# A change to a kernel

A Trainium2 kernel in Tile for eight cores. Each change is traced through the code before it is run; then its result is given, and at the end why.

## The inputs

From the reference program:

~~~python
D_MODEL = 1024
BATCH = 1
SEQ = 256
DEPTH = 2
N_META = 16
D_CONV = D_MODEL // 2
CONV_WIDTH = 3
D_ATTN = D_MODEL - D_CONV
ATTN_HEAD_DIM = 64
N_ATTN_HEADS = D_ATTN // (2 * ATTN_HEAD_DIM)
QK_W = N_ATTN_HEADS * 2 * ATTN_HEAD_DIM
V_W = N_ATTN_HEADS * 2 * ATTN_HEAD_DIM
D_IN = 3 * D_CONV + 2 * QK_W + V_W
ROPE_THETA = 10000.0
Q_BLOCK = 128
D_FF_DENSE = 2816
N_EXPERTS = 8
TOP_K = 2
D_FF_EXPERT = 3584
N_DENSE_LAYERS = (DEPTH + 1) // 2
N_MOE_LAYERS = DEPTH // 2
LN_EPS = 1e-5
RMS_EPS = 1e-5
DEEPNORM_ALPHA = (2 * DEPTH) ** 0.25
DEEPNORM_BETA = (8 * DEPTH) ** -0.25
kernel_name = 'hybrid_conv_diffattn_deepnorm_moe'
_drawn_inputs = setup_float32
def setup_float32(seed: int = 0) -> dict:
    key = jax.random.key(0)
    ks = jax.random.split(key, 26)
    f32 = jnp.float32
    def nrm(k, shape, s):
        return jax.random.normal(k, shape, f32) * s
    def gain(k, shape):
        return 1.0 + 0.01 * jax.random.normal(k, shape, f32)
    return {
        'x': nrm(ks[0], (BATCH, SEQ, D_MODEL), 1.0),
        'meta_tokens': nrm(ks[1], (N_META, D_MODEL), 1.0),
        'ln_emb_g': gain(ks[2], (D_MODEL,)),
        'ln_emb_b': nrm(ks[3], (D_MODEL,), 0.01),
        'w_in': nrm(ks[4], (DEPTH, D_MODEL, D_IN), D_MODEL ** -0.5),
        'conv_w': nrm(ks[5], (DEPTH, CONV_WIDTH, D_CONV), CONV_WIDTH ** -0.5),
        'lambda_q1': nrm(ks[6], (DEPTH, ATTN_HEAD_DIM), 0.1),
        'lambda_k1': nrm(ks[7], (DEPTH, ATTN_HEAD_DIM), 0.1),
        'lambda_q2': nrm(ks[8], (DEPTH, ATTN_HEAD_DIM), 0.1),
        'lambda_k2': nrm(ks[9], (DEPTH, ATTN_HEAD_DIM), 0.1),
        'subln_g': gain(ks[10], (DEPTH, 2 * ATTN_HEAD_DIM)),
        'w_out': nrm(ks[11], (DEPTH, D_MODEL, D_MODEL), D_MODEL ** -0.5 * DEEPNORM_BETA),
        'ln_mix_g': gain(ks[12], (DEPTH, D_MODEL)),
        'ln_mix_b': nrm(ks[13], (DEPTH, D_MODEL), 0.01),
        'ln_ffn_g': gain(ks[14], (DEPTH, D_MODEL)),
        'ln_ffn_b': nrm(ks[15], (DEPTH, D_MODEL), 0.01),
        'w_gate_dense': nrm(ks[16], (N_DENSE_LAYERS, D_MODEL, D_FF_DENSE), D_MODEL ** -0.5),
        'w_up_dense': nrm(ks[17], (N_DENSE_LAYERS, D_MODEL, D_FF_DENSE), D_MODEL ** -0.5),
        'w_down_dense': nrm(ks[18], (N_DENSE_LAYERS, D_FF_DENSE, D_MODEL), D_FF_DENSE ** -0.5 * DEEPNORM_BETA),
        'w_router': nrm(ks[19], (N_MOE_LAYERS, D_MODEL, N_EXPERTS), D_MODEL ** -0.5),
        'w_gate_moe': nrm(ks[20], (N_MOE_LAYERS, N_EXPERTS, D_MODEL, D_FF_EXPERT), D_MODEL ** -0.5),
        'w_up_moe': nrm(ks[21], (N_MOE_LAYERS, N_EXPERTS, D_MODEL, D_FF_EXPERT), D_MODEL ** -0.5),
        'w_down_moe': nrm(ks[22], (N_MOE_LAYERS, N_EXPERTS, D_FF_EXPERT, D_MODEL), D_FF_EXPERT ** -0.5 * DEEPNORM_BETA),
    }
def setup_float32(seed=0):
    import zlib
    import numpy as np
    out = dict(_drawn_inputs(seed))
    spreads = {}
    factors = {'ln_emb_g': 2.888,
     'lambda_q2': 4.388,
     'subln_g': 46.884,
     'ln_mix_g': 2.835,
     'ln_mix_b': 2.772,
     'ln_ffn_g': 2.853,
     'ln_ffn_b': 2.758}
    for name, (base, spread) in spreads.items():
        noise = np.random.default_rng([zlib.crc32(name.encode()), seed]).standard_normal(out[name].shape)
        drawn = base * np.exp(spread * noise) if base else spread * noise
        out[name] = __import__('jax').numpy.asarray(drawn.astype(out[name].dtype))
    for name, factor in factors.items():
        out[name] = (out[name] * factor).astype(out[name].dtype)
    return out
def setup_inputs():
    return {k: jnp.asarray(v).astype(jnp.bfloat16) for k, v in setup_float32(0).items()}
~~~

## The kernel

This version passes the check below.

~~~python
import math
import ml_dtypes
import numpy as np
from concourse import bass, mybir
F32 = mybir.dt.float32
BF = mybir.dt.bfloat16
HF = mybir.dt.float16
I32 = mybir.dt.int32
ALU = mybir.AluOpType
ACTF = mybir.ActivationFunctionType
AX = mybir.AxisListType
NM = 16
T = 272
D = 1024
KT = 8
FF = 352
FE = 3584
NFT = 28
EPS = 1e-5
ALPHA = 4.0 ** 0.25
ENGS = [mybir.EngineType.PE, mybir.EngineType.DVE, mybir.EngineType.Activation, mybir.EngineType.SP]
GROUPS = [list(range(8))]
ALLC = ("core_a", "core_b", "hbm")
def input_shard_spec():
    return {
        "x": (None, ALLC, None),
        "meta_tokens": (ALLC, None),
        "conv_w": (None, None, ("core_a", "core_b")),
        "w_out": (None, None, ALLC),
        "w_gate_dense": (None, None, ALLC),
        "w_up_dense": (None, None, ALLC),
        "w_down_dense": (None, ALLC, None),
        "w_gate_moe": (None, ALLC, None, None),
        "w_up_moe": (None, ALLC, None, None),
        "w_down_moe": (None, ALLC, None, None),
    }
def _tables():
    inv = 1.0 / (10000.0 ** (np.arange(0, 64, 2, dtype=np.float64) / 64))
    pos = np.arange(T, dtype=np.float64)
    ang = np.concatenate([inv, inv])[:, None] * pos[None, :]
    cos = np.tile(np.cos(ang), (2, 1))
    sin = np.tile(np.sin(ang), (2, 1))
    iota = np.tile(np.arange(256, dtype=np.float64)[None, :], (128, 1))
    half, mask = [], []
    for h in range(2):
        qpos = np.concatenate([np.arange(16), 14 + 128 * h + np.arange(130)])
        half.append(np.concatenate([cos[:, qpos] * 0.125, sin[:, qpos] * 0.125], axis=1))
        msk = np.where(np.arange(T)[None, :] <= (16 + 128 * h + np.arange(128))[:, None], 0.0, -1e30)
        mm = np.zeros((128, 16))
        mm[:16] = np.where(np.arange(16)[None, :] <= np.arange(16)[:, None], 0.0, -1e30)
        mask.append(np.concatenate([msk, mm], axis=1))
    hconst = np.stack(half).astype(np.float32)
    mconst = np.stack(mask).astype(ml_dtypes.bfloat16)
    ident = np.eye(128)
    perm = np.zeros((128, 128))
    for m in range(128):
        if m % 64 < 32:
            perm[m + 32, m] = -1.0
        else:
            perm[m - 32, m] = 1.0
    upper = np.triu(np.ones((128, 128)), 1)
    ones = np.ones((128, 128))
    bconst = ident.astype(ml_dtypes.bfloat16)
    sconst = np.concatenate([ones / 1024.0, ident, upper, ones], axis=1).astype(np.float16)
    fconst = np.concatenate([cos, sin, perm, ident, ones / 128.0, iota], axis=1).astype(np.float32)
    return fconst, hconst, mconst, bconst, sconst
def kernel(tc, ins, outs):
    nc = tc.nc
    V, S, P, G, SP = nc.vector, nc.scalar, nc.tensor, nc.gpsimd, nc.sync
    out = outs[0]
    pid = nc.sync.partition_id()
    pidv = nc.vector.partition_id()
    halfv = pidv % 2
    halfs = pid % 2
    grp = pid // 2
    fconst, hconst, mconst, bconst, sconst = _tables()
    fdr = nc.inline_tensor(fconst, name="tab_f")
    hdr = nc.inline_tensor(hconst, name="tab_h")
    mdr = nc.inline_tensor(mconst, name="tab_m")
    bdr = nc.inline_tensor(bconst, name="tab_b")
    sdr = nc.inline_tensor(sconst, name="tab_s")
    import contextlib
    es = contextlib.ExitStack()
    cp = es.enter_context(tc.sbuf_pool(name="consts", bufs=1))
    ap = es.enter_context(tc.sbuf_pool(name="acts", bufs=1))
    mp_ = es.enter_context(tc.sbuf_pool(name="wmoe", bufs=1))
    es1 = contextlib.ExitStack()
    wp = es1.enter_context(tc.sbuf_pool(name="weights", bufs=1))
    fp1 = es1.enter_context(tc.sbuf_pool(name="phase1", bufs=1))
    pp = es.enter_context(tc.psum_pool(name="ps", bufs=1))
    def ps(shape, dtype=F32, tag="b"):
        return pp.tile(shape, dtype, tag=tag, bufs=8, name="ps_" + tag)
    nosync = mybir.DependencyInfo(mybir.DependencyClass.NoSync, mybir.DependencyReason.SCHED_ONLY)
    sync = mybir.DependencyInfo(mybir.DependencyClass.Sync, mybir.DependencyReason.DATA)
    table = dict(load=None, users=[])
    def load_table(name):
        t = S.preload_act_table_set(name)
        for u in table["users"]:
            tc.add_manual_dep(t.ins, u.ins.name, nosync, reason="table")
        table.update(load=t, users=[])
        return t
    def act(out_, in_, func, **kw):
        i = S.activation(out_, in_, func, **kw)
        if table["load"] is not None:
            tc.add_manual_dep(i.ins, table["load"].ins.name, nosync, reason="table")
        table["users"].append(i)
        return i
    def lnexp_table():
        return load_table("natural_log_exp_and_others")
    def silu_table():
        return load_table("silu_and_others")
    lnexp_table()
    manual = contextlib.ExitStack()
    manual.enter_context(tc.manual_schedule(engines={mybir.EngineType.PE, mybir.EngineType.DVE, mybir.EngineType.Activation}))
    xt = fp1.tile([34, D], BF, tag="sm", name="xt")
    identb = cp.tile([128, 128], BF, name="identb")
    SP.dma_start(out=xt[0:2, :], in_=ins["meta_tokens"][:, :])
    SP.dma_start(out=xt[2:34, :], in_=ins["x"][0])
    S.dma_start(out=identb[:], in_=bdr[:, :])
    hcs = cp.tile([128, 4, 128], HF, name="hcs")
    S.dma_start(out=hcs[:], in_=sdr[:].rearrange("p (a b) -> p a b", a=4))
    o1024, ident, upper, ones = (hcs[:, i, :] for i in range(4))
    vr = cp.tile([96, 128], BF, name="vr")
    V.memset(vr[:], 0.0)
    S.dma_start(out=vr[0:8, :], in_=ins["ln_emb_g"].rearrange("(k p) -> k p", p=128))
    S.dma_start(out=vr[8:16, :], in_=ins["ln_emb_b"].rearrange("(k p) -> k p", p=128))
    onesf = cp.tile([128, 128], F32, name="onesf")
    V.memset(onesf[:], 1.0)
    selb = cp.tile([128, 3], HF, name="selb")
    V.memset(selb[:], 0.0)
    epst = cp.tile([128, 1], F32, name="epst")
    V.memset(epst[:], EPS / 256.0)
    epsr = cp.tile([128, 1], F32, name="epsr")
    V.memset(epsr[:], EPS)
    w_in = ins["w_in"]
    def hold(dma, anchor):
        if anchor is not None:
            tc.add_manual_dep(dma.ins, anchor.ins.name, mybir.DependencyInfo(mybir.DependencyClass.Sync, mybir.DependencyReason.DATA), reason="load window")
        return dma
    def new_win(l):
        return wp.tile([128, KT, 768], BF, tag="win", name=f"win{l}")
    def load_win(t, l, which, anchor=None):
        src = w_in[l].rearrange("(k p) e -> p k e", p=128)
        for i in which:
            base = (2048, 1536, 2560, 512, 1024, 0)[i]
            hold(SP.dma_start(out=t[:, :, 128 * i:128 * i + 128], in_=src[:, :, bass.ds(grp * 128 + base, 128)]), anchor)
    def load_wout(l, anchor=None):
        wo = wp.tile([128, 8, 128], BF, tag="wout", name=f"wout{l}")
        hold(SP.dma_start(out=wo[:], in_=ins["w_out"][l].rearrange("(j p) c -> p j c", p=128)), anchor)
        return wo
    win0 = new_win(0)
    load_win(win0, 0, (0,))
    fc = cp.tile([128, 1184], F32, name="fc")
    hc = cp.tile([128, 292], F32, name="hc")
    mk = cp.tile([128, 288], BF, name="mk")
    SP.dma_start(out=fc[:, 0:672], in_=fdr[:, 0:672])
    load_win(win0, 0, (1,))
    SP.dma_start(out=hc[:], in_=hdr[bass.ds(halfs, 1)].rearrange("a p f -> (a p) f"))
    vr2 = cp.tile([64, 128], BF, name="vr2")
    vr3 = cp.tile([16, 128], BF, name="vr3")
    V.memset(vr3[:], 0.0)
    for i, n in enumerate(["lambda_q1", "lambda_q2", "lambda_k1", "lambda_k2"]):
        G.dma_start(out=vr3[2 * i:2 * i + 2, 0:64], in_=ins[n][:, :])
    G.dma_start(out=vr3[8:10, :], in_=ins["subln_g"][:, :])
    G.dma_start(out=vr3[10:16, :], in_=ins["conv_w"].rearrange("l k c -> (l k) c"))
    def load_rest(anchor):
        hold(SP.dma_start(out=mk[:], in_=mdr[bass.ds(halfs, 1)].rearrange("a p f -> (a p) f")), anchor)
        load_win(win0, 0, (2,), anchor)
        for i, n in enumerate(["ln_mix_g", "ln_mix_b", "ln_ffn_g", "ln_ffn_b"]):
            hold(SP.dma_start(out=vr2[16 * i:16 + 16 * i, :], in_=ins[n].rearrange("l (k p) -> (l k) p", p=128)), anchor)
        hold(SP.dma_start(out=fc[:, 672:1184], in_=fdr[:, 672:1184]), anchor)
        load_win(win0, 0, (3, 4, 5), anchor)
    cosk, sink, perm, identf, o128, iota_f = fc[:, 0:272], fc[:, 272:544], fc[:, 544:672], fc[:, 672:800], fc[:, 800:928], fc[:, 928:1184]
    cosq, sinq = hc[:, 0:146], hc[:, 146:292]
    wrt = cp.tile([128, KT, 8], BF, name="wrt")
    wr32 = cp.tile([128, KT, 8], F32, name="wr32")
    wgd = wp.tile([128, KT, FF], BF, name="wgd")
    wud = wp.tile([128, KT, FF], BF, name="wud")
    wdd = wp.tile([128, 3, D], BF, name="wdd")
    def load_ffn(anchor):
        hold(SP.dma_start(out=wgd[:], in_=ins["w_gate_dense"][0].rearrange("(k p) f -> p k f", p=128)), anchor)
        hold(SP.dma_start(out=wud[:], in_=ins["w_up_dense"][0].rearrange("(k p) f -> p k f", p=128)), anchor)
    def load_ffn2(anchor):
        hold(SP.dma_start(out=wdd[:, 0:2, :], in_=ins["w_down_dense"][0, 0:256, :].rearrange("(k p) f -> p k f", p=128)), anchor)
        hold(SP.dma_start(out=wdd[0:96, 2, :], in_=ins["w_down_dense"][0, 256:352, :]), anchor)
    def exchange(*groups):
        shared = [t[:] for _, ts in groups for t in ts]
        with tc.collective(replica_groups=GROUPS, shared_outs=shared, sems=len(groups)) as cc:
            incs = []
            for r, (parts, _) in zip(cc.sems, groups):
                incs.append(sum(cc.remote_dma_broadcast_einops(o, i, remote_sem=r, **k) for o, i, k in parts))
            for r, inc, (_, ts) in zip(cc.sems, incs, groups):
                cc.wait_inc(r, inc, acquire=[t[:] for t in ts])
    def gather_hT(hbs, l):
        pat = dict(repeat="R p k t -> S p k (R t)")
        hTs, groups = [], []
        for i, hb in enumerate(hbs):
            hTs.append([])
            for q in range(2):
                ks = slice(4 * q, 4 * q + 4)
                hT = fp1.tile([128, 4, T], HF, tag=f"hT{i}{q}", name=f"hT{i}{q}_{l}")
                groups.append(([(hT[:, :, 16:272], hb[q][:, :, 2:34], pat), (hT[:, :, 0:16], hb[q][:, :, 0:2], pat)], [hT]))
                hTs[i].append(hT)
        exchange(*groups)
        return hTs
    def warm(n, anchor):
        d = ps([128, 512])
        for _ in range(n):
            mm = P.matmul(d[:], ident, hcs[:].rearrange("p a b -> p (a b)"), start=True, stop=True)
            if anchor is not None:
                tc.add_manual_dep(mm.ins, anchor.ins.name, sync, reason="after")
    def layer_norm(pieces, n, g, b, nm, terms=1, dt=HF, ha=None, dummies=0):
        st = ap.tile([128, KT, 2, 34], HF, tag="st", name="st" + nm)
        s = ap.tile([128, KT, 34], F32, tag="s", name="s" + nm)
        mp, ep = ps([128, n]), ps([128, n])
        for ks, y in pieces:
            for dst in (st[:, ks, 0, 0:n], s[:, ks, 0:n]):
                if ha is None:
                    V.tensor_scalar(dst, y, 0.0625, None, ALU.mult)
                else:
                    V.scalar_tensor_tensor(dst, y, 0.0625, ha[:, ks], ALU.mult, ALU.add)
            act(st[:, ks, 1, 0:n], st[:, ks, 0, 0:n], ACTF.Square)
        for j, dst in ((0, mp), (1, ep)):
            for k in range(KT):
                P.matmul(dst[:], o1024, st[:, k, j, 0:n], start=k == 0, stop=k == KT - 1)
        m2 = ap.tile([128, 3, 34], F32, tag="m2", name="m2" + nm)
        act(m2[:, 0, 0:n], mp[:], ACTF.Square)
        h = ap.tile([128, KT, 34], F32, tag="h", name="h" + nm)
        t1 = ap.tile([128, KT, 34], F32, tag="t1", name="t1" + nm)
        bcm = mp[:].unsqueeze(1).broadcast_to([128, KT, n])
        bcr = m2[:, 1, 0:n].unsqueeze(1).broadcast_to([128, KT, n])
        gf = g.unsqueeze(2).broadcast_to([128, KT, n])
        bf = b.unsqueeze(2).broadcast_to([128, KT, n])
        V.tensor_tensor(t1[:, :, 0:n], s[:, :, 0:n], bcm, ALU.subtract)
        vi = V.tensor_tensor(m2[:, 1, 0:n], ep[:], m2[:, 0, 0:n], ALU.subtract)
        if dummies:
            warm(dummies, vi)
        act(m2[:, 1, 0:n], m2[:, 1, 0:n], ACTF.Ln, bias=epst[:])
        act(m2[:, 1, 0:n], m2[:, 1, 0:n], ACTF.Exp, scale=-0.5)
        V.tensor_tensor(t1[:, :, 0:n], t1[:, :, 0:n], gf, ALU.mult)
        hb = [ap.tile([128, 4, 34], dt, tag=f"hb{q}", name=f"hb{q}{nm}") for q in range(2)]
        kss = [slice(0, 4), slice(4, 8)]
        if terms == 1:
            for q, ks in enumerate(kss):
                V.tensor_tensor(t1[:, ks, 0:n], t1[:, ks, 0:n], bcr[:, ks], ALU.mult)
                V.tensor_tensor(h[:, ks, 0:n], t1[:, ks, 0:n], bf[:, ks], ALU.add)
            for q, ks in enumerate(kss):
                V.tensor_tensor(hb[q][:, :, 0:n], t1[:, ks, 0:n], bf[:, ks], ALU.add)
        else:
            for q, ks in enumerate(kss):
                V.tensor_tensor(t1[:, ks, 0:n], t1[:, ks, 0:n], bcr[:, ks], ALU.mult)
                V.tensor_tensor(hb[q][:, :, 0:n], t1[:, ks, 0:n], bf[:, ks], ALU.add)
        if terms == 0:
            return None, None, h, hb
        hl = [ap.tile([128, 4, 34], dt, tag=f"hl{q}", name=f"hl{q}{nm}") for q in range(2)] if terms == 2 else []
        lo_inst = None
        for q, ks in enumerate(kss if terms == 2 else []):
            V.tensor_tensor(h[:, ks, 0:n], t1[:, ks, 0:n], bf[:, ks], ALU.add)
            lo_inst = V.tensor_tensor(hl[q][:, :, 0:n], h[:, ks, 0:n], hb[q][:, :, 0:n], ALU.subtract)
        nha = ap.tile([128, KT, 34], F32, tag="ha", bufs=2, name="ha" + nm)
        S.mul(nha[:, :, 0:n], h[:, :, 0:n], ALPHA / 16.0)
        return lo_inst, nha, h, [hb, hl]
    xp = ps([128, KT, 34], BF)
    for k in range(KT):
        P.transpose(xp[:, k, :], xt[:, 128 * k:128 * k + 128], identb[0:34, 0:34])
    vec = cp.tile([128, 96], F32, name="vec")
    vps = ps([128, 16], BF)
    P.transpose(vps[:], vr[0:16, :], identb[0:16, 0:16])
    V.tensor_copy(vec[:, 0:16], vps[:])
    lo_inst, ha, h, hb = layer_norm([(slice(0, 8), xp[:])], 34, vec[:, 0:8], vec[:, 8:16], "e", terms=2, dummies=7)
    load_rest(lo_inst)
    def gb(i, l):
        return vec[:, 16 + 32 * i + 8 * l:24 + 32 * i + 8 * l], vec[:, 32 + 32 * i + 8 * l:40 + 32 * i + 8 * l]
    vec3 = cp.tile([128, 16], F32, name="vec3")
    lsc = cp.tile([128, 4], F32, name="lsc")
    lex = cp.tile([128, 4], F32, name="lex")
    nlam = cp.tile([128, 2], F32, name="nlam")
    sg = cp.tile([128, 2], F32, name="sg")
    linit = [0.8 - 0.6 * math.exp(-0.3 * l) for l in range(2)]
    def lambda1():
        vps3 = ps([128, 16], BF)
        P.transpose(vps3[:], vr3[:, :], identb[0:16, 0:16])
        V.tensor_copy(vec3[:], vps3[:])
        V.tensor_tensor(lsc[:], vec3[:, 0:4], vec3[:, 4:8], ALU.mult)
    def lambda2():
        lps = ps([128, 4])
        P.matmul(lps[:], onesf[:], lsc[:], start=True, stop=True)
        act(lex[:], lps[:], ACTF.Exp)
    def lambda3():
        V.tensor_tensor(nlam[:], lex[:, 2:4], lex[:, 0:2], ALU.subtract)
        for l in range(2):
            V.tensor_scalar(nlam[:, l:l + 1], nlam[:, l:l + 1], -linit[l], None, ALU.add)
            V.tensor_scalar(sg[:, l:l + 1], vec3[:, 8 + l:9 + l], 1.0 - linit[l], None, ALU.mult)
    def late():
        vps2 = ps([128, 64], BF)
        P.transpose(vps2[:], vr2[:, :], identb[0:64, 0:64])
        V.tensor_copy(vec[:, 16:80], vps2[:])
    chunk = [mp_.tile([128, 8192], BF, name=f"chunk{c}") for c in range(7)]
    wgc = [t[:, 0:4096].rearrange("p (k f) -> p k f", k=KT) for t in chunk]
    wuc = [t[:, 4096:8192].rearrange("p (k f) -> p k f", k=KT) for t in chunk]
    srcg = ins["w_gate_moe"][0, 0].rearrange("(k p) f -> p k f", p=128)
    srcu = ins["w_up_moe"][0, 0].rearrange("(k p) f -> p k f", p=128)
    srcd = ins["w_down_moe"][0, 0].rearrange("(k p) f -> p k f", p=128)
    moe_chunks = [(w, c, q) for c in range(7) for w in range(2) for q in range(4)]
    def load_moe(n, anchor):
        now = moe_chunks[:n]
        del moe_chunks[:n]
        while now:
            w, c, q = now.pop(0)
            e = q + 1
            if q % 2 == 0 and now and now[0] == (w, c, e):
                now.pop(0)
                e += 1
            dst, src = (wgc, srcg) if w == 0 else (wuc, srcu)
            hold(SP.dma_start(out=dst[c][:, 2 * q:2 * e], in_=src[:, 2 * q:2 * e, 512 * c:512 * c + 512]), anchor)
    def mixer(l, ha, hb, win, loads, after):
        z = l == 0
        q0 = 0 if z else 16
        y0 = 0 if z else 18
        o0 = 0 if z else 16
        def tl(shape, tag, dt=F32, **kw):
            return fp1.tile(shape, dt, tag=tag, name=f"{tag}_{l}", **kw)
        hqs = [[tl([128, 4, 146], f"hq{i}{q}", HF) for q in range(2)] for i in range(2)]
        cv, cy = tl([128, 148], "cv"), tl([128, 146], "cy")
        if z:
            V.memset(cv[:, 0:2], 0.0)
        hTs = gather_hT(hb, f"m{l}")
        def half_tokens(i):
            for q in range(2):
                V.tensor_copy(hqs[i][q][:, :, 16:146], hTs[i][q][:, :, bass.ds(halfv * 128 + 14, 130)])
                if z:
                    S.copy(hqs[i][q][:, :, 0:16], hTs[i][q][:, :, 0:16])
        def proj(dst, w0, xs, lo, steps=range(2 * KT)):
            first = None
            for n_ in steps:
                i, k = divmod(n_, KT)
                mm = P.matmul(dst, win[:, k, w0:w0 + 128], xs[i][k // 4][:, k % 4, lo:], start=n_ == 0, stop=n_ == 2 * KT - 1)
                first = first or mm
            return first
        def vproj(dst, a, steps=range(2 * KT)):
            for n_ in steps:
                i, k = divmod(n_, KT)
                P.matmul(dst, hTs[i][k // 4][:, k % 4, a:a + 128], win[:, k, 256:384], start=n_ == 0, stop=n_ == 2 * KT - 1)
        half_tokens(0)
        kp, qp = ps([128, T]), ps([128, 146])
        first = proj(kp[:], 0, hTs, 0, range(KT))
        wo = load_wout(l, first)
        loads(first)
        proj(qp[:, q0:], 128, hqs, q0, range(KT))
        half_tokens(1)
        proj(kp[:], 0, hTs, 0, range(KT, 2 * KT))
        proj(qp[:, q0:], 128, hqs, q0, range(KT, 2 * KT))
        kx2, kx1, kT = tl([128, T], "k2"), tl([128, T], "k1"), tl([128, T], "kr")
        qx2, qx1, qT = tl([128, 146], "q2"), tl([128, 146], "q1"), tl([128, 146], "qr")
        V.tensor_tensor(kx2[:], kp[:], sink, ALU.mult)
        krp = ps([128, T])
        P.matmul(krp[:], perm, kx2[:], start=True, stop=True)
        V.tensor_tensor(qx2[:, q0:], qp[:, q0:], sinq[:, q0:], ALU.mult)
        vp0 = ps([128, 128])
        vproj(vp0[:], 0, range(4))
        qrp = ps([128, 146])
        P.matmul(qrp[:, q0:], perm, qx2[:, q0:], start=True, stop=True)
        V.tensor_tensor(kx1[:], kp[:], cosk, ALU.mult)
        V.tensor_tensor(qx1[:, q0:], qp[:, q0:], cosq[:, q0:], ALU.mult)
        V.tensor_tensor(kT[:], krp[:], kx1[:], ALU.add)
        V.tensor_tensor(qT[:, q0:], qrp[:, q0:], qx1[:, q0:], ALU.add)
        if z:
            lambda1()
        vproj(vp0[:], 0, range(4, 2 * KT))
        scs = []
        for c in range(2):
            sp_ = ps([128, T])
            P.matmul(sp_[:], identb[:], mk[:, 0:272], start=True, stop=False)
            P.matmul(sp_[:], qT[64 * c:64 * c + 64, 18:146], kT[64 * c:64 * c + 64, :], start=False, stop=True)
            scs.append(sp_)
        smp = []
        if z:
            for c in range(2):
                sp_ = ps([16, 16])
                P.matmul(sp_[:], identb[0:16, 0:16], mk[0:16, 272:288], start=True, stop=False)
                P.matmul(sp_[:], qT[64 * c:64 * c + 64, 0:16], kT[64 * c:64 * c + 64, 0:16], start=False, stop=True)
                smp.append(sp_)
        vb = tl([128, 3, 128], "vb")
        S.copy(vb[:, 0, :], vp0[:])
        if z:
            lambda2()
        vp1 = ps([128, 128])
        vproj(vp1[:], 128)
        pr, nmx, den, rc = tl([128, 2, T], "sm"), tl([128, 2], "nmx"), tl([128, 2], "den"), tl([128, 2], "rc")
        at, ab = (fp1.tile([128, T], F32, tag="f272", bufs=3, name=f"{n}{l}") for n in ("at", "ab"))
        mm8, smm = (tl([16, 8], "mm8"), tl([16, 2, 16], "smm")) if z else (None, None)
        for c in range(2):
            V.tensor_reduce(nmx[:, c:c + 1], scs[c][:], AX.X, ALU.max, negate=True)
            act(pr[:, c, :], scs[c][:], ACTF.Exp, bias=nmx[:, c:c + 1], accum_out=den[:, c:c + 1])
        if z:
            for c in range(2):
                V.tensor_reduce(mm8[:, c:c + 1], smp[c][:], AX.X, ALU.max, negate=True)
                act(smm[:, c, :], smp[c][:], ACTF.Exp, bias=mm8[:, c:c + 1], accum_out=mm8[:, 2 + c:3 + c])
            lambda3()
        V.reciprocal(rc[:, 0:1], den[:, 0:1])
        V.tensor_scalar(at[:], pr[:, 0, :], rc[:, 0:1], None, ALU.mult)
        V.reciprocal(rc[:, 1:2], den[:, 1:2])
        V.tensor_tensor(rc[:, 1:2], rc[:, 1:2], nlam[:, l:l + 1], ALU.mult)
        V.scalar_tensor_tensor(ab[:], pr[:, 1, :], rc[:, 1:2], at[:], ALU.mult, ALU.add)
        S.copy(vb[:, 1, :], vp1[:])
        vq = ps([128, 16])
        for n_ in range(2 * KT):
            i, k = divmod(n_, KT)
            P.matmul(vq[:], win[:, k, 256:384], hTs[i][k // 4][:, k % 4, 256:272], start=n_ == 0, stop=n_ == 2 * KT - 1)
        vqs = tl([128, 16], "vqs")
        S.copy(vqs[:], vq[:])
        cpp = ps([128, 146])
        proj(cpp[:, q0:], 384, hqs, q0, range(8))
        vp2 = ps([16, 128])
        P.transpose(vp2[:], vqs[:], identf)
        S.copy(vb[0:16, 2, :], vp2[:])
        ktl = [(0, 128), (128, 256), (256, 272)]
        aT = tl([128, 3, 128], "aT")
        atp = ps([128, 3, 128], F32)
        for j, (a, b) in enumerate(ktl):
            P.transpose(atp[0:b - a, j, :], ab[:, a:b], identf)
        if z:
            amt, amb, aTm = tl([16, 16], "amt"), tl([16, 16], "amb"), tl([16, 16], "aTm")
            V.reciprocal(mm8[:, 4:6], mm8[:, 2:4])
            V.tensor_tensor(mm8[:, 5:6], mm8[:, 5:6], nlam[0:16, l:l + 1], ALU.mult)
            V.tensor_scalar(amt[:], smm[:, 0, :], mm8[:, 4:5], None, ALU.mult)
            V.scalar_tensor_tensor(amb[:], smm[:, 1, :], mm8[:, 5:6], amt[:], ALU.mult, ALU.add)
            amp = ps([16, 16], F32)
            P.transpose(amp[:], amb[:], identf[0:16, 0:16])
        V.tensor_copy(aT[:, 0:2, :], atp[:, 0:2, :])
        S.copy(aT[0:16, 2, :], atp[0:16, 2, :])
        if z:
            V.tensor_copy(aTm[:], amp[:])
        proj(cpp[:, q0:], 384, hqs, q0, range(8, 16))
        op = ps([128, 144])
        for j, (a, b) in enumerate(ktl):
            P.matmul(op[:, 16:144], vb[0:b - a, j, :], aT[0:b - a, j, :], start=j == 0, stop=j == 2)
        if z:
            P.matmul(op[:, 0:16], vb[0:16, 0, :], aTm[:], start=True, stop=True)
        osq, rs = tl([128, 144], "osq"), tl([128, 144], "rs")
        act(osq[:, o0:], op[:, o0:], ACTF.Square)
        hp = ps([128, 146])
        proj(hp[:, q0:], 512, hqs, q0, range(5))
        rp = ps([128, 144])
        P.matmul(rp[:, o0:], o128, osq[:, o0:], start=True, stop=True)
        act(rs[:, o0:], rp[:, o0:], ACTF.Ln, bias=epsr[:])
        act(rs[:, o0:], rs[:, o0:], ACTF.Exp, scale=-0.5)
        ma = [tl([128, 144], f"ma{i}", HF) for i in range(2)]
        V.scalar_tensor_tensor(rs[:, o0:], op[:, o0:], sg[:, l:l + 1], rs[:, o0:], ALU.mult, ALU.mult)
        proj(hp[:, q0:], 512, hqs, q0, range(5, 16))
        bp = ps([128, 146])
        proj(bp[:, q0:], 640, hqs, q0)
        hh = tl([128, 146], "hh")
        S.copy(hh[:, q0:], hp[:, q0:])
        S.copy(ma[0][:, o0:], rs[:, o0:])
        V.tensor_tensor(cv[:, 2 + q0:148], cpp[:, q0:], hh[:, q0:], ALU.mult)
        V.tensor_tensor(ma[1][:, o0:], rs[:, o0:], ma[0][:, o0:], ALU.subtract)
        cm = [tl([128, 146], f"cm{i}", HF) for i in range(2)]
        cw = [vec3[:, 10 + 3 * l + j:11 + 3 * l + j] for j in range(3)]
        V.tensor_scalar(cy[:, y0:], cv[:, y0:146], cw[0], None, ALU.mult)
        V.scalar_tensor_tensor(cy[:, y0:], cv[:, y0 + 1:147], cw[1], cy[:, y0:], ALU.mult, ALU.add)
        V.scalar_tensor_tensor(cy[:, y0:], cv[:, y0 + 2:148], cw[2], cy[:, y0:], ALU.mult, ALU.add)
        V.tensor_tensor(cy[:, y0:], cy[:, y0:], bp[:, y0:], ALU.mult)
        V.tensor_copy(cm[0][:, y0:], cy[:, y0:])
        conv_done = V.tensor_tensor(cm[1][:, y0:], cy[:, y0:], cm[0][:, y0:], ALU.subtract)
        if z:
            late()
        load_moe(2, conv_done)
        cT = [ap.tile([128, 8, 144], HF, tag=("part", "rv")[i], name=f"cT{i}{l}") for i in range(2)]
        mT = [fp1.tile([128, 8, 144], HF, tag=f"mT{i}", name=f"mT{i}{l}") for i in range(2)]
        pat = dict(repeat="R p t -> S p R t")
        groups = [([(mT[i][:, :, o0:], ma[i][:, o0:], pat)], [mT[i]]) for i in range(2)]
        for i in range(2):
            parts = [(cT[i][:, :, 16:144], cm[i][:, 18:146], pat)]
            if z:
                parts.append((cT[i][:, :, 0:16], cm[i][:, 0:16], pat))
            groups.append((parts, [cT[i]]))
        exchange(*groups)
        yp = ps([128, 256])
        ypm = ps([128, 16]) if l == 0 else None
        if not z:
            V.tensor_copy(wr32[:], wrt[:])
        warm(2, None)
        seq = [(4 + g, mT[i][:, 2 * g:2 * g + 2, 16:144], mT[i][:, 2 * g, 0:16]) for i in range(2) for g in range(4)]
        seq += [(j, cT[i][:, 2 * j:2 * j + 2, 16:144], cT[i][:, 2 * j, 0:16]) for i in range(2) for j in range(4)]
        for n_, (j, xm, xmeta) in enumerate(seq):
            if n_ == 8:
                warm(2, None)
            P.matmul(yp[:], wo[:, j, :], xm, start=n_ == 0, stop=n_ == 15)
            if l == 0:
                P.matmul(ypm[:], wo[:, j, :], xmeta, start=n_ == 0, stop=n_ == 15)
        ysb = fp1.tile([128, T], F32, tag="f272", bufs=3, name=f"ysb{l}")
        after(V.tensor_copy(ysb[:, 16:144], yp[:, 0:128]))
        S.copy(ysb[:, 144:], yp[:, 128:])
        pat = dict(rearrange="R p (S t) -> S p R t")
        n = 34 if l == 0 else 32
        yr = ap.tile([128, 8, 34], F32, tag="yr", name=f"yr{l}")
        parts = [(yr[:, :, 2:34], ysb[:, 16:272], pat)]
        if l == 0:
            S.copy(ysb[:, 0:16], ypm[:])
            parts.append((yr[:, :, 0:2], ysb[:, 0:16], pat))
        exchange((parts, [yr]))
        warm(3, None)
        o = 34 - n
        gg, bb = gb(0, l)
        return layer_norm([(slice(0, 8), yr[:, :, o:34])], n, gg, bb, f"m{l}", terms=2 - l, ha=ha[:, :, o:34], dummies=6 if z else 2)
    def loads0(a):
        load_ffn(a)
        load_moe(2, a)
    def loads01(a):
        load_ffn2(a)
        load_moe(3, a)
    _, ha, h, hb = mixer(0, ha, hb, win0, loads0, loads01)
    silu_table()
    hTs = gather_hT(hb, "f")
    fts = [(0, 128), (128, 256), (256, 352)]
    av = [fp1.tile([128, 3, T], HF, tag=f"mT{t}", name=f"av{t}") for t in range(2)]
    win1 = new_win(1)
    for i, (a, b) in enumerate(fts):
        m = b - a
        gp_, up_ = ps([128, T]), ps([128, T])
        first = None
        for t in range(2):
            for dst, w in ((gp_, wgd), (up_, wud)):
                for k in range(KT):
                    mm = P.matmul(dst[0:m, :], w[:, k, a:b], hTs[t][k // 4][:, k % 4, :], start=k == 0 and t == 0, stop=k == KT - 1 and t == 1)
                    first = first or mm
        if i == 0:
            load_win(win1, 1, range(6), first)
        if i == 1:
            load_moe(8, first)
        if i == 2:
            load_moe(2, first)
        th = fp1.tile([128, T], F32, tag="f272", bufs=3, name="th")
        act(th[0:m], gp_[0:m, :], ACTF.Silu)
        V.tensor_tensor(th[0:m], th[0:m], up_[0:m, :], ALU.mult)
        S.copy(av[0][0:m, i, :], th[0:m])
        V.tensor_tensor(av[1][0:m, i, :], th[0:m], av[0][0:m, i, :], ALU.subtract)
    lnexp_table()
    parts_ = [[fp1.tile([128, 4, T], HF, tag=f"hT{i}{q}", name=f"part{i}{q}") for q in range(2)] for i in range(2)]
    for m0 in range(0, KT, 4):
        dps = [ps([128, T]) for _ in range(4)]
        for n_ in range(6):
            i, t = divmod(n_, 2)
            a, b = fts[i]
            for m in (range(m0, m0 + 4) if n_ < 4 else ()):
                P.matmul(dps[m - m0][:], wdd[0:b - a, i, 128 * m:128 * m + 128], av[t][0:b - a, i, :], start=n_ == 0, stop=False)
        a, b = fts[2]
        for m in range(m0, m0 + 4):
            dp = dps[m - m0]
            for t in range(2):
                mm = P.matmul(dp[:], wdd[0:b - a, 2, 128 * m:128 * m + 128], av[t][0:b - a, 2, :], start=False, stop=t == 1)
            S.copy(parts_[0][m // 4][:, m % 4, :], dp[:])
            last_part = V.tensor_tensor(parts_[1][m // 4][:, m % 4, :], dp[:], parts_[0][m // 4][:, m % 4, :], ALU.subtract)
        if m0 == 0:
            load_moe(2, last_part)
    load_moe(5, last_part)
    warm(5, mm)
    pat = dict(rearrange="R p k (S t) -> S p R k t")
    rvs = [ap.tile([128, 2, 8, 4, 34], HF, tag=t, name=f"rvf{t}") for t in ("part", "rv")]
    groups = []
    for b_ in range(2):
        ks = slice(4 * b_, 4 * b_ + 4)
        parts = []
        for i in range(2):
            parts.append((rvs[b_][:, i, :, :, 2:34], parts_[i][b_][:, :, 16:272], pat))
            parts.append((rvs[b_][:, i, :, :, 0:2], parts_[i][b_][:, :, 0:16], pat))
        groups.append((parts, [rvs[b_]]))
    exchange(*groups)
    pieces = []
    for b_ in range(2):
        sp_ = ps([128, 4, 34])
        for i in range(2):
            for r in range(8):
                P.matmul(sp_[:], ident, rvs[b_][:, i, r], start=r == 0 and i == 0, stop=r == 7 and i == 1)
        pieces.append((slice(4 * b_, 4 * b_ + 4), sp_[:]))
    gg, bb = gb(1, 0)
    _, ha, h, hb = layer_norm(pieces, 34, gg, bb, "f0", terms=2, ha=ha, dummies=7)
    def loads1(a):
        load_moe(14, a)
        hold(SP.dma_start(out=wrt[:], in_=ins["w_router"][0].rearrange("(k p) e -> p k e", p=128)), a)
    _, ha, h, hb = mixer(1, ha, hb, win1, loads1, lambda a: load_moe(6, a))
    es1.close()
    ap2 = es.enter_context(tc.sbuf_pool(name="phase2", bufs=1, reuse_waits="tile"))
    iota = ap2.tile([128, 256], HF, name="iota16")
    G.tensor_scalar(iota[:], iota_f, 1.0, None, ALU.add)
    hb = hb[0]
    arms = [256, 128, 96, 80]
    lp = ps([32, 8])
    for k in range(KT):
        P.matmul(lp[:], h[:, k, 0:32], wr32[:, k, :], start=k == 0, stop=k == KT - 1)
    lg = ap2.tile([32, 8], F32, name="lg")
    V.tensor_copy(lg[:], lp[:])
    tms = []
    for q in range(2):
        tp = ps([32, 4, 128], HF)
        for k in range(4):
            P.transpose(tp[:, k, :], hb[q][:, k, 0:32], ident)
        tm = ap2.tile([32, 512], HF, name=f"tm{q}")
        tm_done = (V.tensor_copy if q else S.copy)(tm[:].rearrange("p (k f) -> p k f", k=4), tp[:])
        tms.append(tm)
    warm(3, None)
    lga = ap2.tile([128, 2, 8], F32, name="lga")
    htms = [ap2.tile([128, 2, 512], HF, name=f"htm{q}") for q in range(2)]
    pat = dict(repeat="R (h t) d -> S (R t) h d", sizes={"h": 2})
    exchange(([(lga[:], lg[:], pat)], [lga]), *[([(htms[q][:], tms[q][:], pat)], [htms[q]]) for q in range(2)])
    load_moe(len(moe_chunks), tm_done)
    m8 = ap2.tile([128, 2, 8], F32, name="m8")
    own = ap2.tile([128, 2], F32, name="own")
    V.tensor_copy(own[:], lga[:, :, bass.ds(pidv, 1)].rearrange("p h o -> p (h o)"))
    for j in range(2):
        V.max(m8[:, j, :], lga[:, j, :])
    V.tensor_tensor(selb[:, 1:3], own[:], m8[:, :, 1], ALU.is_ge)
    tps = ps([128, 1])
    P.matmul(tps[:], ones, selb[:, 1:2], start=True, stop=False)
    P.matmul(tps[:], ones, selb[:, 2:3], start=False, stop=True)
    pps = ps([128, 2])
    P.matmul(pps[:], upper, selb[:, 1:3], start=True, stop=False)
    P.matmul(pps[:], ones, selb[:, 0:2], start=False, stop=True)
    warm(3, None)
    cnt = ap2.tile([128, 1], I32, name="cnt")
    ca = ap2.tile([128, 2], F32, name="ca")
    V.tensor_scalar(ca[:, 0:1], tps[:], float(arms[1]), None, ALU.is_le)
    V.scalar_tensor_tensor(ca[:, 1:2], tps[:], float(arms[2]), ca[:, 0:1], ALU.is_le, ALU.add)
    V.scalar_tensor_tensor(cnt[:], tps[:], float(arms[3]), ca[:, 1:2], ALU.is_le, ALU.add)
    pos = ap2.tile([128, 2], F32, name="pos")
    pos_done = V.scalar_tensor_tensor(pos[:], pps[:], 1.0, selb[:, 1:3], ALU.add, ALU.mult)
    oh = ap2.tile([128, 2, 256], HF, name="oh")
    gm = ap2.tile([128, 2, 256], HF, name="gm")
    for j in range(2):
        V.tensor_scalar(oh[:, j, :], iota[:], pos[:, j:j + 1], None, ALU.is_equal)
    hg = ap2.tile([128, KT, 256], HF, name="hg")
    wd0 = ap2.tile([128, NFT, 256], BF, name="wd0")
    hold(SP.dma_start(out=wd0[:], in_=srcd[:, :, 0:256]), pos_done)
    def gather(c0, c1):
        for q in range(2):
            gp_ = ps([128, 4, c1 - c0])
            for k in range(4):
                for j in range(2):
                    P.matmul(gp_[:, k, :], htms[q][:, j, 128 * k:128 * k + 128], oh[:, j, c0:c1], start=j == 0, stop=j == 1)
            V.tensor_copy(hg[:, 4 * q:4 * q + 2, c0:c1], gp_[:, 0:2, :])
            S.copy(hg[:, 4 * q + 2:4 * q + 4, c0:c1], gp_[:, 2:4, :])
    dl = ap2.tile([128, 2, 2], F32, name="dl")
    gcol = ap2.tile([128, 2], F32, name="gcol")
    V.tensor_tensor(dl[:, 0, :], own[:], m8[:, :, 0], ALU.subtract)
    V.tensor_tensor(dl[:, 1, :], m8[:, :, 1], m8[:, :, 0], ALU.subtract)
    act(dl[:], dl[:], ACTF.Exp)
    nv = nc.values_load(cnt[0:1, 0:1], min_val=0, max_val=3, engines=ENGS)
    gather(0, 128)
    table_inst = silu_table()
    manual.close()
    def gates():
        V.tensor_scalar(gcol[:], dl[:, 1, :], 1.0, None, ALU.add)
        V.reciprocal(gcol[:], gcol[:])
        V.tensor_tensor(gcol[:], gcol[:], dl[:, 0, :], ALU.mult)
        for j in range(2):
            V.tensor_scalar(gm[:, j, :], iota[:], pos[:, j:j + 1], gcol[:, j:j + 1], ALU.is_equal, ALU.mult)
    gT = ap2.tile([128, 2, 8, 2, 16], HF, name="gT")
    aE = ap2.tile([128, NFT, 256], HF, name="aE")
    yE = ap2.tile([128, KT, 256], HF, name="yE")
    yt = ap2.tile([128, 2, D], HF, name="yt")
    sig = ap2.tile([128, 2, 512], F32, name="sig")
    part = ap.tile([128, KT, T], HF, tag="part", name="partm")
    def evac(i, o, x):
        if i % 2:
            S.copy(o, x)
        else:
            V.tensor_copy(o, x)
    def expert(C):
        nb = (C + 127) // 128
        cw = min(C, 128)
        per = 512 // C if C > 64 else 4
        per = min(per, 4)
        if C > 128:
            gather(128, C)
        gates()
        wds = []
        for f0 in range(0, NFT, per):
            gp_, up_ = ps([128, per, C]), ps([128, per, C])
            for dst, wc_ in ((gp_, wgc), (up_, wuc)):
                for f in range(f0, f0 + per):
                    for k in range(KT):
                        P.matmul(dst[:, f - f0, :], wc_[f // 4][:, k, 128 * (f % 4):128 * (f % 4) + 128], hg[:, k, 0:C], start=k == 0, stop=k == KT - 1)
            sg_ = sig[:, (f0 // per) % 2, 0:per * C].rearrange("p (a c) -> p a c", a=per)
            silu_inst = S.activation(sg_, gp_[:], ACTF.Silu)
            tc.add_manual_dep(silu_inst.ins, table_inst.ins.name, nosync, reason="table")
            V.tensor_tensor(aE[:, f0:f0 + per, 0:C], sg_, up_[:], ALU.mult)
        t_ = S.preload_act_table_set("natural_log_exp_and_others")
        tc.add_manual_dep(t_.ins, silu_inst.ins.name, nosync, reason="table")
        for blk in range(nb):
            for j in range(2):
                gtp = ps([128, 128], HF)
                P.transpose(gtp[0:cw, :], gm[:, j, 128 * blk:128 * blk + cw], ident)
                V.tensor_copy(gT[0:cw, blk, :, j, :], gtp[0:cw, :].rearrange("p (r t) -> p r t", r=8))
        for q in range(4):
            if q == 0:
                wds.append(wd0)
                continue
            wd = chunk[q - 1][:, 0:7168].rearrange("p (f c) -> p f c", f=NFT)
            for f0 in range(0, NFT, 7 if q == 3 else NFT):
                f1 = f0 + (7 if q == 3 else NFT)
                SP.dma_start(out=wd[:, f0:f1], in_=srcd[:, f0:f1, 256 * q:256 * q + 256])
            wds.append(wd)
        def back(m):
            ytp = ps([128, nb, 128], HF)
            for blk in range(nb):
                P.transpose(ytp[0:cw, blk, :], yE[:, m, 128 * blk:128 * blk + cw], ident)
            evac(m + 1, yt[0:cw, 0:nb, 128 * m:128 * m + 128], ytp[0:cw])
        def scatter(m):
            fp = ps([128, 256])
            for blk in range(nb):
                P.matmul(fp[:], yt[0:cw, blk, 128 * m:128 * m + 128], gT[0:cw, blk].rearrange("p r h t -> p (r h t)"), start=blk == 0, stop=blk == nb - 1)
            evac(m, part[:, m, 0:256], fp[:])
        def down(m, dp, f0, f1):
            for f in range(f0, f1):
                P.matmul(dp[:], wds[m // 2][:, f, 128 * (m % 2):128 * (m % 2) + 128], aE[:, f, 0:C], start=f == 0, stop=f == NFT - 1)
            if f1 == NFT:
                evac(m, yE[:, m, 0:C], dp[:])
        for m in range(KT - 2):
            down(m, ps([128, C]), 0, NFT)
            if m >= 1:
                back(m - 1)
            if m >= 2:
                scatter(m - 2)
        dps = [ps([128, C]) for _ in range(2)]
        for f0 in range(0, NFT, 7):
            for i in range(2):
                down(6 + i, dps[i], f0, f0 + 7)
            if f0 == 0:
                back(5)
                scatter(4)
            if f0 == 7:
                scatter(5)
        back(6)
        back(7)
        scatter(6)
        scatter(7)
    table.update(load=None, users=[])
    for i in tc.Switch({e: nv for e in ENGS}, len(arms)):
        expert(arms[i])
    rvs = [ap.tile([128, 8, 4, 32], HF, tag="rv", name="rvm0"), ap2.tile([128, 8, 4, 32], HF, name="rvm1")]
    pat = dict(rearrange="R p k (S t) -> S p R k t")
    exchange(*[([(rvs[i][:], part[:, 4 * i:4 * i + 4, 0:256], pat)], [rvs[i]]) for i in range(2)])
    pieces = []
    for i in range(2):
        ks = slice(4 * i, 4 * i + 4)
        sp_ = ps([128, 4, 32])
        for r in range(8):
            P.matmul(sp_[:], ident, rvs[i][:, r], start=r == 0, stop=r == 7)
        pieces.append((ks, sp_[:]))
    gg, bb = gb(1, 1)
    _, _, h, hb = layer_norm(pieces, 32, gg, bb, "f1", terms=0, dt=BF, ha=ha[:, :, 0:32])
    ob = [chunk[5 + i][0:32, 0:4096].rearrange("p (r d) -> p r d", r=8) for i in range(2)]
    groups = []
    for i in range(2):
        tp = ps([32, 4, 128], BF)
        for k in range(4):
            P.transpose(tp[:, k, :], hb[i][:, k, 0:32], identb)
        to = ap2.tile([32, 512], BF, name=f"to{i}")
        (S.copy if i else V.tensor_copy)(to[:].rearrange("p (k f) -> p k f", k=4), tp[:])
        groups.append(([(ob[i][:], to[:], dict(repeat="R p d -> S p R d"))], [ob[i]]))
    exchange(*groups)
    for i in range(2):
        (S if i else SP).dma_start(out=out[0].rearrange("(r p) d -> p r d", r=8)[:, :, 512 * i:512 * i + 512], in_=ob[i][:])
    es.close()
~~~

## The check

Each version is built for the chip and then run in the instruction-level simulator with its race detector on. The run must end, and the outputs must be finite and agree with the reference within bounds. A version can fail by a data race, a semaphore race, a deadlock, NaN or inf, wrong values, a read of memory that it has not written, or a refusal by the build. The simulator fills memory that was never written with NaN and refuses most reads of bytes that still belong to an earlier tile. Tile gives a tile its slot at its first write; tiles of one tag take their slots in the order in which the code first writes them, while other ready work may be reordered; a deadlock over slots is found when the kernel is built.

## Change 1, to the kernel above

~~~diff
--- before.py
+++ after.py
@@ -128,6 +128,9 @@
     V.memset(onesf[:], 1.0)
     selb = cp.tile([128, 3], HF, name="selb")
     V.memset(selb[:], 0.0)
+    thr = cp.tile([1, 8], F32, name="thr")
+    for i, a in enumerate([128, 104, 96, 88, 80]):
+        V.memset(thr[:, i:i + 1], float(a))
     epst = cp.tile([128, 1], F32, name="epst")
     V.memset(epst[:], EPS / 256.0)
     epsr = cp.tile([128, 1], F32, name="epsr")
@@ -173,7 +176,9 @@
     cosk, sink, perm, identf, o128, iota_f = fc[:, 0:272], fc[:, 272:544], fc[:, 544:672], fc[:, 672:800], fc[:, 800:928], fc[:, 928:1184]
     cosq, sinq = hc[:, 0:146], hc[:, 146:292]
     wrt = cp.tile([128, KT, 8], BF, name="wrt")
-    wr32 = cp.tile([128, KT, 8], F32, name="wr32")
+    gbw = cp.tile([128, KT, 2, 8], F32, name="gbw")
+    gbs = cp.tile([32, 2, 8], F32, name="gbs")
+    lg = cp.tile([32, 8], F32, name="lg")
     wgd = wp.tile([128, KT, FF], BF, name="wgd")
     wud = wp.tile([128, KT, FF], BF, name="wud")
     wdd = wp.tile([128, 3, D], BF, name="wdd")
@@ -209,10 +214,14 @@
             mm = P.matmul(d[:], ident, hcs[:].rearrange("p a b -> p (a b)"), start=True, stop=True)
             if anchor is not None:
                 tc.add_manual_dep(mm.ins, anchor.ins.name, sync, reason="after")
-    def layer_norm(pieces, n, g, b, nm, terms=1, dt=HF, ha=None, dummies=0):
+    def layer_norm(pieces, n, g, b, nm, terms=1, dt=HF, ha=None, dummies=0, rt=None):
         st = ap.tile([128, KT, 2, 34], HF, tag="st", name="st" + nm)
         s = ap.tile([128, KT, 34], F32, tag="s", name="s" + nm)
-        mp, ep = ps([128, n]), ps([128, n])
+        c = n + (rt is not None)
+        mp, ep = ps([128, c]), ps([128, c])
+        if rt:
+            V.memset(mp[:, n:c], 0.0)
+            V.memset(ep[:, n:c], 0.0)
         for ks, y in pieces:
             for dst in (st[:, ks, 0, 0:n], s[:, ks, 0:n]):
                 if ha is None:
@@ -222,30 +231,40 @@
             act(st[:, ks, 1, 0:n], st[:, ks, 0, 0:n], ACTF.Square)
         for j, dst in ((0, mp), (1, ep)):
             for k in range(KT):
-                P.matmul(dst[:], o1024, st[:, k, j, 0:n], start=k == 0, stop=k == KT - 1)
+                P.matmul(dst[:, 0:n], o1024, st[:, k, j, 0:n], start=k == 0, stop=k == KT - 1)
+            for k in range(KT if rt else 0):
+                P.matmul(dst[0:32, n:c], st[:, k, j, 0:32], o1024[:, 0:1], start=k == 0, stop=k == KT - 1)
         m2 = ap.tile([128, 3, 34], F32, tag="m2", name="m2" + nm)
-        act(m2[:, 0, 0:n], mp[:], ACTF.Square)
+        act(m2[:, 0, 0:c], mp[:], ACTF.Square)
+        if rt:
+            gbw, gbs, lg = rt
+            lp = ps([32, 8])
+            for k in range(KT):
+                P.matmul(lp[:], s[:, k, 0:32], gbw[:, k, 0, :], start=k == 0, stop=k == KT - 1)
         h = ap.tile([128, KT, 34], F32, tag="h", name="h" + nm)
         t1 = ap.tile([128, KT, 34], F32, tag="t1", name="t1" + nm)
-        bcm = mp[:].unsqueeze(1).broadcast_to([128, KT, n])
+        bcm = mp[:, 0:n].unsqueeze(1).broadcast_to([128, KT, n])
         bcr = m2[:, 1, 0:n].unsqueeze(1).broadcast_to([128, KT, n])
         gf = g.unsqueeze(2).broadcast_to([128, KT, n])
         bf = b.unsqueeze(2).broadcast_to([128, KT, n])
+        vi = V.tensor_tensor(m2[:, 1, 0:c], ep[:], m2[:, 0, 0:c], ALU.subtract)
         V.tensor_tensor(t1[:, :, 0:n], s[:, :, 0:n], bcm, ALU.subtract)
-        vi = V.tensor_tensor(m2[:, 1, 0:n], ep[:], m2[:, 0, 0:n], ALU.subtract)
         if dummies:
             warm(dummies, vi)
-        act(m2[:, 1, 0:n], m2[:, 1, 0:n], ACTF.Ln, bias=epst[:])
-        act(m2[:, 1, 0:n], m2[:, 1, 0:n], ACTF.Exp, scale=-0.5)
+        act(m2[:, 1, 0:c], m2[:, 1, 0:c], ACTF.Ln, bias=epst[:])
+        act(m2[:, 1, 0:c], m2[:, 1, 0:c], ACTF.Exp, scale=-0.5)
         V.tensor_tensor(t1[:, :, 0:n], t1[:, :, 0:n], gf, ALU.mult)
+        if rt:
+            V.scalar_tensor_tensor(lg[:], gbs[:, 0, :], mp[0:32, n:c], lp[:], ALU.mult, ALU.add)
+            lg_done = V.scalar_tensor_tensor(lg[:], lg[:], m2[0:32, 1, n:c], gbs[:, 1, :], ALU.mult, ALU.add)
+            load_moe(1, lg_done)
         hb = [ap.tile([128, 4, 34], dt, tag=f"hb{q}", name=f"hb{q}{nm}") for q in range(2)]
         kss = [slice(0, 4), slice(4, 8)]
         if terms == 1:
             for q, ks in enumerate(kss):
                 V.tensor_tensor(t1[:, ks, 0:n], t1[:, ks, 0:n], bcr[:, ks], ALU.mult)
-                V.tensor_tensor(h[:, ks, 0:n], t1[:, ks, 0:n], bf[:, ks], ALU.add)
-            for q, ks in enumerate(kss):
                 V.tensor_tensor(hb[q][:, :, 0:n], t1[:, ks, 0:n], bf[:, ks], ALU.add)
+            G.tensor_tensor(h[:, :, 0:n], t1[:, :, 0:n], bf, ALU.add)
         else:
             for q, ks in enumerate(kss):
                 V.tensor_tensor(t1[:, ks, 0:n], t1[:, ks, 0:n], bcr[:, ks], ALU.mult)
@@ -479,7 +498,13 @@
         yp = ps([128, 256])
         ypm = ps([128, 16]) if l == 0 else None
         if not z:
-            V.tensor_copy(wr32[:], wrt[:])
+            for j, v in enumerate(gb(0, 1)):
+                V.tensor_tensor(gbw[:, :, j, :], wrt[:], v.unsqueeze(2).broadcast_to([128, KT, 8]), ALU.mult)
+            gbp = ps([32, 2, 8])
+            for k in range(KT):
+                P.matmul(gbp[:], onesf[:, 0:32], gbw[:, k], start=k == 0, stop=k == KT - 1)
+            V.tensor_scalar(gbs[:, 0, :], gbp[:, 0, :], -1.0, None, ALU.mult)
+            V.tensor_copy(gbs[:, 1, :], gbp[:, 1, :])
         warm(2, None)
         seq = [(4 + g, mT[i][:, 2 * g:2 * g + 2, 16:144], mT[i][:, 2 * g, 0:16]) for i in range(2) for g in range(4)]
         seq += [(j, cT[i][:, 2 * j:2 * j + 2, 16:144], cT[i][:, 2 * j, 0:16]) for i in range(2) for j in range(4)]
@@ -503,7 +528,7 @@
         warm(3, None)
         o = 34 - n
         gg, bb = gb(0, l)
-        return layer_norm([(slice(0, 8), yr[:, :, o:34])], n, gg, bb, f"m{l}", terms=2 - l, ha=ha[:, :, o:34], dummies=6 if z else 2)
+        return layer_norm([(slice(0, 8), yr[:, :, o:34])], n, gg, bb, f"m{l}", terms=2 - l, ha=ha[:, :, o:34], dummies=6 if z else 2, rt=None if z else (gbw, gbs, lg))
     def loads0(a):
         load_ffn(a)
         load_moe(2, a)
@@ -579,18 +604,13 @@
     def loads1(a):
         load_moe(14, a)
         hold(SP.dma_start(out=wrt[:], in_=ins["w_router"][0].rearrange("(k p) e -> p k e", p=128)), a)
-    _, ha, h, hb = mixer(1, ha, hb, win1, loads1, lambda a: load_moe(6, a))
+    _, ha, h, hb = mixer(1, ha, hb, win1, loads1, lambda a: load_moe(4, a))
     es1.close()
     ap2 = es.enter_context(tc.sbuf_pool(name="phase2", bufs=1, reuse_waits="tile"))
     iota = ap2.tile([128, 256], HF, name="iota16")
     G.tensor_scalar(iota[:], iota_f, 1.0, None, ALU.add)
     hb = hb[0]
-    arms = [256, 128, 96, 80]
-    lp = ps([32, 8])
-    for k in range(KT):
-        P.matmul(lp[:], h[:, k, 0:32], wr32[:, k, :], start=k == 0, stop=k == KT - 1)
-    lg = ap2.tile([32, 8], F32, name="lg")
-    V.tensor_copy(lg[:], lp[:])
+    arms = [256, 128, 104, 96, 88, 80]
     tms = []
     for q in range(2):
         tp = ps([32, 4, 128], HF)
@@ -618,13 +638,18 @@
     P.matmul(pps[:], upper, selb[:, 1:3], start=True, stop=False)
     P.matmul(pps[:], ones, selb[:, 0:2], start=False, stop=True)
     warm(3, None)
-    cnt = ap2.tile([128, 1], I32, name="cnt")
-    ca = ap2.tile([128, 2], F32, name="ca")
-    V.tensor_scalar(ca[:, 0:1], tps[:], float(arms[1]), None, ALU.is_le)
-    V.scalar_tensor_tensor(ca[:, 1:2], tps[:], float(arms[2]), ca[:, 0:1], ALU.is_le, ALU.add)
-    V.scalar_tensor_tensor(cnt[:], tps[:], float(arms[3]), ca[:, 1:2], ALU.is_le, ALU.add)
+    cnt = ap2.tile([1, 1], I32, name="cnt")
+    ca = ap2.tile([1, 8], F32, name="ca")
+    V.tensor_scalar(ca[:, 0:len(arms) - 1], thr[:, 0:len(arms) - 1], tps[0:1, 0:1], None, ALU.is_ge)
+    V.tensor_reduce(cnt[:], ca[:, 0:len(arms) - 1], AX.X, ALU.add)
+    dl = ap2.tile([128, 2, 2], F32, name="dl")
+    gcol = ap2.tile([128, 2], F32, name="gcol")
     pos = ap2.tile([128, 2], F32, name="pos")
     pos_done = V.scalar_tensor_tensor(pos[:], pps[:], 1.0, selb[:, 1:3], ALU.add, ALU.mult)
+    V.tensor_tensor(dl[:, 0, :], own[:], m8[:, :, 0], ALU.subtract)
+    V.tensor_tensor(dl[:, 1, :], m8[:, :, 1], m8[:, :, 0], ALU.subtract)
+    act(dl[:], dl[:], ACTF.Exp)
+    table_inst = silu_table()
     oh = ap2.tile([128, 2, 256], HF, name="oh")
     gm = ap2.tile([128, 2, 256], HF, name="gm")
     for j in range(2):
@@ -640,14 +665,7 @@
                     P.matmul(gp_[:, k, :], htms[q][:, j, 128 * k:128 * k + 128], oh[:, j, c0:c1], start=j == 0, stop=j == 1)
             V.tensor_copy(hg[:, 4 * q:4 * q + 2, c0:c1], gp_[:, 0:2, :])
             S.copy(hg[:, 4 * q + 2:4 * q + 4, c0:c1], gp_[:, 2:4, :])
-    dl = ap2.tile([128, 2, 2], F32, name="dl")
-    gcol = ap2.tile([128, 2], F32, name="gcol")
-    V.tensor_tensor(dl[:, 0, :], own[:], m8[:, :, 0], ALU.subtract)
-    V.tensor_tensor(dl[:, 1, :], m8[:, :, 1], m8[:, :, 0], ALU.subtract)
-    act(dl[:], dl[:], ACTF.Exp)
-    nv = nc.values_load(cnt[0:1, 0:1], min_val=0, max_val=3, engines=ENGS)
-    gather(0, 128)
-    table_inst = silu_table()
+    nv = nc.values_load(cnt[0:1, 0:1], min_val=0, max_val=len(arms) - 1, engines=ENGS)
     manual.close()
     def gates():
         V.tensor_scalar(gcol[:], dl[:, 1, :], 1.0, None, ALU.add)
@@ -671,8 +689,8 @@
         cw = min(C, 128)
         per = 512 // C if C > 64 else 4
         per = min(per, 4)
-        if C > 128:
-            gather(128, C)
+        for c0 in range(0, C, 128):
+            gather(c0, min(c0 + 128, C))
         gates()
         wds = []
         for f0 in range(0, NFT, per):
~~~

### Trace

Step 1, inventory.
- `thr`: [1,8] F32 in `consts`; five one-element memsets.
- `wr32` is replaced by `gbw` [128,8,2,8], `gbs` [32,2,8] and `lg` [32,8], all in `consts`.
- `layer_norm` gains `rt`. With it, `mp` and `ep` have c = 33 columns, the extra column is zeroed, eight [32,1] matmuls per statistic fill it, `lp` is computed from `s`, `lg` comes from two DVE ops, and `load_moe(1)` follows.
- Variance is issued before the t1 subtraction. For terms == 1, `h` moves to GpSimd.
- Mixer 1 builds `gbw`, `gbp` and `gbs`.
- `load_moe(6)` becomes 4. There are six arms. `cnt` comes from a compare and a reduce. `dl`, Exp and the silu table move up. `gather` moves wholly into the arms.

Step 2, space. Per partition, rounding each tile to 32 bytes.
- `wmoe`: 7·16384 = 114688.
- `consts`: about 10480 (fc 4736, hc 1184, hcs 1024, mk 576, onesf 512, gbw 512, vec 384, the rest small).
- `acts`: 1088·5 (st, s, h, t1, yr) + 416 + 576 + 576 + 2176 + 4352 + 4352 = 17888.
- `weights`: 12288+2048+5632+5632+6144 = 31744.
- `phase1`: about 36288.

The total is about 211088 against about 208 KiB (about 212800), so about 1700 bytes remain. The growth is 256+64+32+32 = 384. `phase2` sums to about 59200, below the 68032 of the two pools it replaces. It fits.

Step 3, the algebra. The old logit is Σ((s−μ)·g·r + b)·w. The new one is r·(Σ s·g·w − μ·Σ g·w) + Σ b·w. `gbw[:, :, 0, :]` is g·w and index 1 is b·w. `gb(0,1)` gives vec columns 24:32 and 40:48, which `late()` wrote in mixer 0. `gbp` sums over partitions through `onesf[:, 0:32]` and over k by accumulation, so all 32 rows hold the sums. `gbs[:,0]` is negated. First op: `gbs0·mean + lp`; second: `lg·rstd + gbs1`. `s` carries the 1/16 scale, and `epst` is EPS/256, so r matches `s`. The two forms are equal up to fp32 rounding.

Step 4, is the extra PSUM column sound? n = 32, c = 33. `V.memset(mp[:, n:c], 0.0)` zeroes column 32 on 128 partitions in fp32. The k = 0 matmul into `dst[:, 0:n]` clears the bank's bits but not its data. After k = 7 that group is closed. Then `dst[0:32, n:c]` with start=True clears quadrant 0's bits again. The Trainium skill's PSUM page says only bits are cleared, so columns 0:32 keep their sums, and nothing accumulates there later. For k = 1..7 column 32's bit is set, so it adds. Stationary is `st[:, k, j, 0:32]`, moving is `o1024[:, 0:1]`; both are fp16, output [32,1]. Rows 32..127 of column 32 stay 0 in both tiles: variance 0, Ln(EPS/256), Exp: finite. `m2[:, *, 0:33]` lies within 34. Every element read by the Square and the subtraction has been written.

Step 5, operands of the logit ops. `gbs[:, 0, :]` is SBUF, `mp[0:32, n:c]` is a pointer scalar in PSUM, `lp[:]` is a PSUM tensor. The skill's PSUM page allows one PSUM tensor input and does not count pointer scalars. The second op is all SBUF, in place on `lg`. All start at partition 0, so no split-quadrant pair arises. Lengths are 32×8 throughout.

Step 6, slots of tag "b". Near the end of mixer 1 the first-write order is gbp, warm, yp, warm, warm, mp, ep, lp, warm. `yp` is named before `gbp` but first written after it, and a slot is taken at the write. Could the memset of `mp` block DVE on a slot whose reader comes later on DVE? The eight tiles before `mp` include bp, gbp and yp at the latest; all have their DVE and ACT reads earlier in code. `gbp`'s matmuls precede the warm ones in PE order and need only `gbw`, whose `wrt` load was anchored early in the mixer. No cycle.

Step 7, `h` on GpSimd. `G.tensor_tensor(h[:, :, 0:n], t1[:, :, 0:n], bf, ALU.add)` reads only SBUF, and each core's partitions are its own. `t1` is final after both DVE multiplies. `S.mul(nha...)` waits for it. The Pool add depends only on work that precedes it, so ACT is not held by anything behind it. PE no longer reads `h` for logits.

Step 8, chunk counts. 7·2·4 = 56 items. Mixer 0 takes 2+2+3 = 7, dense 8+2+2+5 = 17, giving 24; mixer 1 takes 14+2+4, giving 44; `layer_norm` takes 1, index 44 = chunk 5, w = 1, q = 0, a single piece 0:2. The remainder begins at q = 1, odd, so it loads 2:4 alone; q = 2,3 pair. All 56 are loaded. `load_moe` is defined before this call runs.

Step 9, the arm index. `thr` = 128,104,96,88,80, and the compare `thr >= count` reads elements 0..4 only, all written. Count 200 gives 0 (256); 110 gives 1 (128); 100 gives 2 (104); 90 gives 3 (96); 84 gives 4 (88); 70 gives 5 (80). max_val 5 agrees with six arms. The scalar `tps[0:1, 0:1]` is one fp32 PSUM value.

Step 10, `V.tensor_reduce(cnt[:], ca[:, 0:len(arms) - 1], AX.X, ALU.add)` writes I32 from F32. Is an add-reduction into an integer output accepted? The skill's rejection of int32 concerns the instruction that reads the accumulator, and `tensor_reduce` here names no accumulator output. Arithmetic is fp32 and sums of at most 5 are exact. Whether the builder's low-precision check covers an int32 result of an add is not shown by the printed lines; this remains open.

Step 11, the arms. C = 104: per = 512//104 = 4, 416 columns fit one bank; C = 88: min(5,4) = 4, 352 columns. `sig` holds 512. Transposes write 104 or 88 partitions from 0, 128 columns each, so pairs stay aligned. `gather(0, C)` writes `hg[:, :, 0:C]` exactly as far as it is read; C = 256 runs 0:128 and 128:256. `gather`'s tile [128,4,88] is at most one bank. Copies into all of k = 0..7 are made.

Step 12, tables. The Exp of `dl` is registered as a user, and `silu_table()` depends on it; Silu depends on `table_inst`. Between them the only compute that ACT runs is copies. `gates` reads `dl` after the Exp through a tracked dependence. `dl` and `gcol` are now allocated before use.

Step 13, weighing. No ordering, value or space fault follows from the lines. The riskiest new access is the Square over `mp` with its extra column, closed by `V.memset(mp[:, n:c], 0.0)` and the bits-only clearing. The one exposure left is a build refusal of the int32 add-reduction. The forecast is a pass, with refusal the main alternative.

Verdict before the run: it passes the check (chance of passing: 62 in 100).

### Result

The version was refused by the build.

~~~text
ValueError: Not accumulating in float32! This might be a precision bug. Fix or silence `with nc.allow_low_precision(reason=...):`
~~~

## Trying a fix

Step 10 left this open and it is the fault. The message's "Not accumulating in float32!" is the builder's answer to `V.tensor_reduce(cnt[:], ca[:, 0:len(arms) - 1], AX.X, ALU.add)`, whose output `cnt` is I32. The repair must sum into F32 and convert separately, without `allow_low_precision`.

~~~diff
--- before.py
+++ after.py
@@ -642,5 +642,6 @@
     ca = ap2.tile([1, 8], F32, name="ca")
     V.tensor_scalar(ca[:, 0:len(arms) - 1], thr[:, 0:len(arms) - 1], tps[0:1, 0:1], None, ALU.is_ge)
-    V.tensor_reduce(cnt[:], ca[:, 0:len(arms) - 1], AX.X, ALU.add)
+    V.tensor_reduce(ca[:, 7:8], ca[:, 0:len(arms) - 1], AX.X, ALU.add)
+    V.tensor_copy(cnt[:], ca[:, 7:8])
     dl = ap2.tile([128, 2, 2], F32, name="dl")
     gcol = ap2.tile([128, 2], F32, name="gcol")
~~~

The sum now lands in F32 column 7 of `ca`, which the compare, writing columns 0 to 4, leaves free, so input and output are disjoint. The copy turns an exact integer from 0 to 5 into I32. No tile is added and the space total stands. The other printed `tensor_reduce` calls are maxima into F32. What remains is a fault the refusal hid, in the extra PSUM column, the Pool add or the gathers in six arms; steps 4, 7 and 11 make that unlikely. Chance of passing: 82 in 100.

The patched version passed the check.

The run confirms that the I32 add-reduction was what the build refused, and no second fault showed; the patched version was not run on a chip. The patch cures the fault at the price of one more Vector copy before `values_load`. "must sum into F32 and convert separately" is too strong: the earlier `V.scalar_tensor_tensor(cnt[:], ...)` compared, added and wrote I32 without a reduction, and it built.

## Why change 1 failed

The rule comes from the message, and the passing run pins it to this line: a `tensor_reduce` that adds has to have a float32 result unless low precision is expressly allowed. The check goes by types and not by values, so a sum of at most five zeros and ones is refused too.

Before the change, `cnt` was I32 as well, but `V.scalar_tensor_tensor(cnt[:], tps[:], float(arms[3]), ca[:, 1:2], ALU.is_le, ALU.add)` is elementwise and reduces nothing.

On a chip. The build refuses this version, so no program exists and nothing reaches a chip.

The trace in hindsight. Step 10 quoted the right line and named the right check, then left it open, and step 13 forecast a pass with refusal as the main alternative. The small exact sum and the accumulator-read rule, on which step 10 leaned, do not answer a type check. The F32 `ca` and I32 `cnt` in an `ALU.add` reduction allowed the refusal to be suspected; the rule itself appears only in the message, so the code could not settle it.

To carry over. When an elementwise add is replaced by a `tensor_reduce` with `ALU.add`, check the output tile's dtype: unless low precision is expressly allowed, the build refuses an I32 result, however small and exact the sum is. Reducing into F32 and converting with a copy is one way to meet the rule.
